# Two transformer layers with attention, windowed pooling, dense and mixture-of-experts feed-forward

A Trainium2 kernel in raw Bass, and a series of changes to it. Each change is traced through the code, then its result is given.

The sync engine streams weight units of 2048 columns from HBM into the six slots of `ring`: modulation, mixing and dense units in straight code, then two experts per turn of an `sp.Fori` loop with four turns. The scalar engine copies each mixing or feed-forward unit into one of three places of `w_hi`, the vector engine writes the remainder into `w_lo`, and the tensor engine forms each such product from three matmuls on the split operands. Each `slot_full` semaphore counts the loads into one slot, and `s_hi` and `s_lo` count the splits in each place. A load waits for the `lo` (for a modulation unit, the matmul) that last read its slot, and a `hi` waits for the matmuls that last read its place. Inside the loop the waits are computed from the turn, with 22 splits per place and turn.

## The kernel

This version passes the check below. Parts that the changes do not touch are left out, as marked.

~~~python
import concourse.bass as bass
from concourse import mybir
from contextlib import ExitStack
import numpy as np
P = 128
D = 1024
KD = D // P
DEPTH = 2
N_PROMPT, N_SAMPLE, PAST = 128, 256, 128
N = N_PROMPT + N_SAMPLE
NT = N // P
HD = 64
N_HEADS, N_KV = 8, 2
ATTN = N_HEADS * HD
KV_W = N_KV * HD
POOL_W = D - ATTN
WINDOWS = (2, 4, 8, 16)
NG = len(WINDOWS)
IN_COLS = ATTN + 2 * KV_W + POOL_W
FF = 2816
NF = FF // P
NE = 8
GRID_W = 64
THETA = 10000.0
EPS = 1e-6
SLOTS = 6
SPLIT = 3
UCOLS = 256
UNIT = KD * UCOLS
MODS = 6 * KD
ADA_UNITS = 6 * D // UCOLS
MIX_UNITS = 6 + D // UCOLS
GROUPS = NF // 2
FF_UNITS = 3 * GROUPS
ITEM = 6
NQ = ATTN // P
NQK = NQ + N_KV
PAD = max(WINDOWS) // 2
PADW = PAD + N_PROMPT + PAD + N_SAMPLE + PAD
SEQS = ((0, N_PROMPT), (N_PROMPT, N))
PADDED = (PAD, 2 * PAD + N_PROMPT)
UNITS = [(t, h) for t in range(NT) for h in range(N_HEADS)]
NU = len(UNITS)
C_ID, C_ONE, C_BLK, C_PERM, C_TRI = 0, P, 2 * P, 3 * P, 4 * P
C_IOTA = 5 * P
C_RANK = C_IOTA + N
C_SEL = C_RANK + NE
N_CONST = C_SEL + 2
M_COS, M_SIN, M_INV = 0, N_SAMPLE, 2 * N_SAMPLE
N_MTAB = M_INV + NG * N
# ... lines 51 to 79 left out
def build(nc, x_prompt, x_sample, cache_k, cache_v, c, c_ctx, norm1_w, norm2_w, ada_w, ada_b,
# ... lines 81 to 86 left out
    ALU = mybir.AluOpType
    ACT = mybir.ActivationFunctionType
    AX = mybir.AxisListType
    ds = bass.ds
    ctx = ExitStack()
    with ctx:
        def sb(name, shape, dt=f32):
            return ctx.enter_context(nc.sbuf_tensor(name, shape, dt))
        def sem(name):
            return ctx.enter_context(nc.semaphore(name))
# ... lines 97 to 120 left out
        def part(t, at, *dims):
            n = int(np.prod(dims))
            v = t[:, at:at + n]
            if len(dims) == 2:
                return v.rearrange("p (a b) -> p a b", a=dims[0])
            if len(dims) == 3:
                return v.rearrange("p (a b c) -> p a b c", a=dims[0], b=dims[1])
            return v
# ... lines 129 to 156 left out
        mtab = part(tables, 0, N_MTAB)
        pw = part(tables, N_MTAB, DEPTH * NG, P)
        bank = [ctx.enter_context(nc.psum_tensor(f"bank{i}", [P, 512], f32)) for i in range(8)]
        ident = const[:, C_ID:C_ID + P]
# ... lines 161 to 167 left out
        R_CTX, R_C, R_PS, R_QN, R_KN, R_END = 0, KD, 2 * KD, 2 * KD + DEPTH * NG, 2 * KD + DEPTH * NG + 2, 2 * KD + DEPTH * NG + 4
        def adab(l):
            return cols[:, 0, l * MODS:(l + 1) * MODS]
        def normw(n):
            a = DEPTH * MODS + (n % 2) * DEPTH * KD + (n // 2) * KD
            return cols[:, 0, a:a + KD]
        slot_full = [sem(f"slot_full{s}") for s in range(SLOTS)]
        A0 = [0, ADA_UNITS + MIX_UNITS + FF_UNITS]
        M0 = [a + ADA_UNITS for a in A0]
        F0 = [m + MIX_UNITS for m in M0]
        def slot(i):
            return ring[:, i % SLOTS, :]
        def block(i):
            return slot(i).rearrange("p (k n) -> p k n", k=KD)
        def loads(i):
            def n(u):
                for l in range(DEPTH):
                    if u == M0[l] + 2:
                        return 4
                    if u >= F0[l] and (l == 1 or u < F0[0] + FF_UNITS):
                        return 2 if (u - F0[l]) % 3 < 2 else 1
                return 1
            return sum(n(u) for u in range(i % SLOTS, i + 1, SLOTS))
        def wait_unit(eng, i, turns=0):
            if isinstance(turns, int):
                eng.wait_ge(slot_full[i % SLOTS], 16 * loads(i))
            else:
                per_turn = loads(i + 2 * FF_UNITS) - loads(i)
                eng.wait_ge(slot_full[i % SLOTS], turns * (16 * per_turn) + 16 * (loads(i) - per_turn))
        def order(i):
            return i - ADA_UNITS * (1 if i < A0[1] else 2)
        def split_count(sems, i, turns=0):
            n = order(i) // SPLIT + 1
            per_turn = 2 * FF_UNITS // SPLIT
            return sems[order(i) % SPLIT], n if isinstance(turns, int) else turns * per_turn + (n - per_turn)
        def hi_of(i):
            return w_hi[:, order(i) % SPLIT, :]
        def lo_of(i):
            return w_lo[:, order(i) % SPLIT, :]
        s_x, s_const, s_mtab, s_rows, s_pw, s_cache, s_router = map(
            sem, ("x_in", "const_in", "mtab_in", "rows_in", "pw_in", "cache_in", "router_in"))
        s_xt, s_xa, s_xv = sem("x_transposed"), sem("x_kept_act"), sem("x_kept_dve")
        s_colsT, s_cols, s_cond = sem("cols_transposed"), sem("cols_kept"), sem("cond_silu")
        s_pad = sem("pads_zeroed")
        s_dve, s_act, s_pool = sem("dve_step"), sem("act_step"), sem("pool_step")
        per = lambda name, n=DEPTH: [sem(f"{name}{i}") for i in range(n)]
        s_ada, s_mod, s_apk, s_apm = per("ada_done"), per("mod_ready"), per("ada_kept"), per("ada_summed")
        s_c0 = sem("cond_zeroed")
        s_hi, s_lo = per("weights_hi", SPLIT), per("weights_lo", SPLIT)
        s_naf, s_nhi = sem("norm_affine"), sem("norm_hi")
        s_nsq, s_nss, s_nvar, s_nstd, s_nt, s_nh = map(sem, (
# ... lines 219 to 232 left out
        S = {n: sem(f"ff_{n}") for n in ("first", "up", "silu", "mul", "tr", "g_hi", "g_lo", "down",
                                          "y_act", "y_dve", "back", "x_add")}
        def item(part, g, s, ns):
            return part * (ITEM * GROUPS) + ITEM * g + (s + 1) * (ITEM // ns)
        s_hnt, s_hna, s_hnv = sem("h_nat_transposed"), sem("h_nat_act"), sem("h_nat_dve")
        s_lg, s_dl, s_ed, s_sel, s_posd, s_route = map(sem, (
# ... lines 239 to 243 left out
        N_ROW_LOADS, N_CACHE_LOADS = 10, 3 * DEPTH
        def by_count(eng, e, body, none=False):
            n = eng.value_load(counts[:, e if isinstance(e, slice) else ds(e, 1)], min_val=0, max_val=N + 1)
            with eng.If(n <= P):
                body(1)
            with eng.Else():
                with eng.If(n <= 2 * P):
                    body(2)
                with eng.Else():
                    if not none:
                        body(3)
                    else:
                        with eng.If(n <= N):
                            body(3)
                        with eng.Else():
                            body(0)
        def gather_banks(ns):
            return (0, 2, 3) if ns < 3 else (0,)
        blockctx = ctx.enter_context(nc.Block())
        @blockctx.sync
        def _(sp):
            def free(i):
                u = i - SLOTS
                if u < 0:
                    return
                for l in range(DEPTH):
                    if A0[l] <= u < M0[l]:
                        sp.wait_ge(s_ada[l], u - A0[l] + 1)
                        return
                sp.wait_ge(*split_count(s_lo, u))
            def columns(i, w, a, n=UCOLS):
                free(i)
                sp.dma_start(block(i)[:, :, 0:n],
                             w[:, a:a + n].rearrange("(k p) n -> p k n", p=P)).then_inc(slot_full[i % SLOTS], 16)
            def ff_unit(i, j, w1, w3, w2):
                g, kind = j // 3, j % 3
                full = slot_full[i % SLOTS]
                if kind < 2:
                    dst = slot(i).rearrange("p (k m n) -> p k m n", k=KD // 2, m=2)
                    r = kind * (D // 2)
                    for m, w in enumerate((w1, w3)):
                        sp.dma_start(dst[:, :, m, :], w[r:r + D // 2, g * UCOLS:(g + 1) * UCOLS].rearrange(
                            "(k p) n -> p k n", p=P)).then_inc(full, 16)
                else:
                    sp.dma_start(slot(i).rearrange("p (f n) -> p f n", f=2),
                                 w2[g * 2 * P:(g + 1) * 2 * P, :].rearrange("(f p) n -> p f n", p=P)).then_inc(full, 16)
            for l in range(DEPTH):
                for u in range(ADA_UNITS):
                    columns(A0[l] + u, ada_w[l], u * UCOLS)
                m = M0[l]
                columns(m, w_in[l], 0)
                columns(m + 1, w_in[l], UCOLS)
                free(m + 2)
                dst = block(m + 2).rearrange("p k (g r n) -> p k g r n", g=N_KV, r=2)
                for g in range(N_KV):
                    src = w_in[l][:, ATTN + g * HD:ATTN + (g + 1) * HD].rearrange("(k p) n -> p k n", p=P)
                    for r in range(2):
                        sp.dma_start(dst[:, :, g, r, :], src).then_inc(slot_full[(m + 2) % SLOTS], 16)
                columns(m + 3, w_in[l], ATTN + 2 * KV_W)
                columns(m + 4, w_in[l], ATTN + 2 * KV_W + UCOLS)
                columns(m + 5, w_in[l], ATTN + KV_W, KV_W)
                for u in range(D // UCOLS):
                    columns(m + 6 + u, w_o[l], u * UCOLS)
                if l == 0:
                    for j in range(FF_UNITS):
                        free(F0[0] + j)
                        ff_unit(F0[0] + j, j, ffn_w1[0], ffn_w3[0], ffn_w2[0])
            with sp.Fori(1, NE // 2 + 1) as turn:
                for q in range(2):
                    w1, w3, w2 = (w[0, ds(2 * turn - 2 + q, 1)].rearrange("o k n -> (o k) n")
                                  for w in (moe_w1, moe_w3, moe_w2))
                    for j in range(FF_UNITS):
                        i = F0[1] + q * FF_UNITS + j
                        sp.wait_ge(*split_count(s_lo, i - SLOTS, turn))
                        ff_unit(i, j, w1, w3, w2)
            sp.wait_ge(s_ya, NT)
            sp.wait_ge(s_yv, NT)
            sp.dma_start(y_prompt[0], y_sb[:, 0, :]).then_inc(s_out, 16)
            sp.dma_start(y_sample[0].rearrange("(t p) d -> p t d", p=P), y_sb[:, 1:NT, :]).then_inc(s_out, 16)
            sp.wait_ge(s_out, 32)
            for l in range(DEPTH):
                sp.wait_ge(s_kv[l], 32)
        @blockctx.tensor
        def _(pe):
            mm, tr = nc.tensor.matmul, nc.tensor.transpose
            pe.wait_ge(s_const, 16)
# ... lines 330 to 339 left out
            def three(out, a_hi_, a_lo_, b_hi_, b_lo_, first, last):
                mm(out, a_hi_, b_hi_, start=first, stop=False)
                mm(out, a_hi_, b_lo_, start=False, stop=False)
                return mm(out, a_lo_, b_hi_, start=False, stop=last)
            def wait_split(i, turns=0):
                pe.wait_ge(*split_count(s_lo, i, turns))
            def split_block(t, i):
                return t(i).rearrange("p (k n) -> p k n", k=KD)
            def ada(l):
                if l == 1:
                    pe.wait_ge(S["x_add"], 6)
                if l == 0:
                    pe.wait_ge(s_cond, 1)
                    pe.wait_ge(s_xv, 4)
                    pe.wait_ge(s_xa, 4)
                for u in range(ADA_UNITS + 1):
                    if u < ADA_UNITS:
                        wait_unit(pe, A0[l] + u)
                        if u >= 2:
                            pe.wait_ge(s_apk[l], u - 1)
# ... lines 360 to 372 left out
            def norm(n):
                for k in range(KD):
                    pe.wait_ge(s_nsq, n * KD + k + 1)
                    last = mm(bank[0][:, 0:N], ones, hf[:, k, :], start=(k == 0), stop=(k == KD - 1))
                last.then_inc(s_nss, 1)
            def projections(l):
                m = M0[l]
                nchunk = NQK + NG + 1
                for j in range(nchunk + 3):
                    if j < nchunk:
                        u = m + j // 2
                        if j % 2 == 0:
                            wait_split(u)
                        wh, wl = split_block(hi_of, u), split_block(lo_of, u)
                        if 3 <= j < NQK + 3:
                            pe.wait_ge(s_sq[l], j - 2)
                        elif j >= NQK + 3:
                            pe.wait_ge(s_u[l], j - 2 - NQK)
                        n = slice(j % 2 * P, (j % 2 + 1) * P)
                        for k in range(KD):
                            if j == 0:
                                pe.wait_ge(s_nh, 2 * l * KD + k + 1)
                            last = three(bank[j % 3][:, 0:N], wh[:, k, n], wl[:, k, n], a_hi[:, k, :], a_lo[:, k, :],
                                         k == 0, k == KD - 1)
                        last.then_inc(s_proj[l], 1)
                    i = j - 1
                    if 0 <= i < NQK:
                        pe.wait_ge(s_sq[l], i + 1)
                        if i >= 2:
                            pe.wait_ge(s_var[l], i - 1)
                        mm(bank[3 + i % 2][:, 0:N], blocks, sq[:, i % 3, :], start=True, stop=True).then_inc(s_ss[l], 1)
                    i = j - 3
                    if 0 <= i < NQK:
                        pe.wait_ge(s_qn[l], i + 1)
                        if i >= 2:
                            pe.wait_ge(s_qk[l], i - 1)
                        mm(bank[5 + i % 2][:, 0:N_SAMPLE], perm, qn[:, i, N_PROMPT:N],
                           start=True, stop=True).then_inc(s_rot[l], 1)
                pe.wait_ge(s_vT[l], 1)
                for t in range(NT):
                    last = tr(bank[0][:, t * KV_W:(t + 1) * KV_W], vT[:, t * P:(t + 1) * P], ident)
                last.then_inc(s_vn[l], 1)
                pe.wait_ge(s_var[l], NQK)
                for g in range(N_KV):
                    last = tr(bank[3][:, g * P:(g + 1) * P], qn[:, NQ + g, 0:N_PROMPT], ident)
                last.then_inc(s_kt[l], 1)
                pe.wait_ge(s_cache, 16 * N_CACHE_LOADS)
                for g in range(N_KV):
                    last = tr(bank[4][:, g * P:(g + 1) * P], kc_nat[:, l, g * P:(g + 1) * P], ident)
                last.then_inc(s_kct[l], 1)
            def pooling(l):
                pe.wait_ge(s_pw, 16)
                for g in range(NG):
                    pe.wait_ge(s_d[l], g + 1)
                    if g == 0:
                        pe.wait_ge(s_av[l], NU // 2)
                    if g >= 2:
                        pe.wait_ge(s_pooled[l], g - 1)
                    mm(bank[g % 2][:, 0:N], pw[:, l * NG + g, :], diff[:, g, :],
                       start=True, stop=True).then_inc(s_pool_mm[l], 1)
            def attention(l):
# ... lines 434 to 437 left out
                for s in range(NU + 3):
# ... lines 439 to 453 left out
                    if 0 <= i < NU:
                        t, h = UNITS[i]
                        pe.wait_ge(s_pn[l], i + 1)
                        if i >= 2:
                            pe.wait_ge(s_ptk[l], i - 1)
                        for kt in range(1 if t == 0 else NT):
                            last = tr(bank[3 + i % 2][:, kt * P:(kt + 1) * P],
                                      probs[:, i % 3, kt * P:(kt + 1) * P], ident)
                        last.then_inc(s_pt[l], 1)
                    i = s - 3
                    if 0 <= i < NU:
# ... lines 465 to 469 left out
                        b = bank[5 + i // 2 % 2]
                        vs = [v_new[:, 0, :]] if t == 0 else [v_new[:, 1, :], v_new[:, 2, :], vc[:, l, :]]
                        for kt, v in enumerate(vs):
                            last = mm(b[a:a + HD, 0:P], v[:, g * HD:(g + 1) * HD],
# ... lines 474 to 476 left out
            def output(l):
                pe.wait_ge(s_pooled[l], NG)
                for d in range(KD):
                    i = M0[l] + 6 + d // 2
                    if d % 2 == 0:
                        wait_split(i)
                    if d >= 4:
                        pe.wait_ge(s_x1[l], d - 3)
                    wh, wl = split_block(hi_of, i), split_block(lo_of, i)
                    n = slice(d % 2 * P, (d % 2 + 1) * P)
                    for k in range(KD):
                        last = three(bank[2 + d % 4][:, 0:N], wh[:, k, n], wl[:, k, n], a_hi[:, k, :], a_lo[:, k, :],
                                     k == 0, k == KD - 1)
                    last.then_inc(s_wo[l], 1)
            def feed_forward(part, F, turns, ns):
                def down(g, s):
                    B = F + 3 * g + 2
                    if s == 0:
                        wait_split(B, turns)
                    pe.wait_ge(S["g_lo"], item(part, g, s, ns))
                    wh, wl = (t(B).rearrange("p (f n) -> p f n", f=2) for t in (hi_of, lo_of))
                    for f in range(2):
                        for a_, w_ in ((g_hi, wh), (g_hi, wl), (g_lo, wh)):
                            for half in range(2):
                                first = g == 0 and f == 0 and a_ is g_hi and w_ is wh
                                final = g == GROUPS - 1 and f == 1 and a_ is g_lo
                                last = mm(bank[6 - 2 * s + half][:, :], a_[:, f, :],
                                          w_[:, f, half * 512:(half + 1) * 512], start=first, stop=final)
                    last.then_inc(S["down"], ITEM // ns)
                before = None
                for g in range(GROUPS):
                    for s in range(ns):
                        for k in range(KD):
                            U = F + 3 * g + k // 4
                            if s == 0 and k % 4 == 0:
                                wait_split(U, turns)
                            wh, wl = (t(U).rearrange("p (k n) -> p k n", k=KD // 2)[:, k % 4, :]
                                      for t in (hi_of, lo_of))
                            tile = slice(s * P, (s + 1) * P)
                            last = three(bank[0][:, :], a_hi[:, k, tile], a_lo[:, k, tile], wh, wl,
                                         k == 0, k == KD - 1)
                            if k == 3 and s == ns - 1:
                                last.then_inc(S["first"], 1)
                        last.then_inc(S["up"], ITEM // ns)
                        if before:
                            down(*before)
                        pe.wait_ge(S["mul"], item(part, g, s, ns))
                        for f in range(2):
                            last = tr(bank[1][:, f * P:(f + 1) * P], g_nat[:, f * P:(f + 1) * P], ident)
                        last.then_inc(S["tr"], ITEM // ns)
                        before = (g, s)
                return lambda: down(*before)
            def dense():
                feed_forward(0, F0[0], 0, NT)()
                pe.wait_ge(S["y_act"], 1)
                pe.wait_ge(S["y_dve"], 1)
                for d in range(KD):
                    if d >= 4:
                        pe.wait_ge(S["x_add"], d - 3)
                    for t in range(NT):
                        last = tr(bank[4 + d % 4][:, t * P:(t + 1) * P], y_sb[:, t, d * P:(d + 1) * P], ident)
                    last.then_inc(S["back"], 1)
# ... lines 539 to 583 left out
            def scatter(e, ns, odd):
                pe.wait_ge(S["y_act"], e + 2)
                pe.wait_ge(S["y_dve"], e + 2)
                for d in range(KD):
                    if d >= 4:
                        pe.wait_ge(S["x_add"], e * KD + KD + d - 3)
                    for s in range(ns):
                        last = mm(bank[4 + d % 4][:, 0:N], y_sb[:, s, d * P:(d + 1) * P],
                                  gatedT[odd][:, s, :], start=(s == 0), stop=(s == ns - 1))
                    last.then_inc(S["back"], 1)
# ... lines 594 to 609 left out
            by_count(pe, slice(0, 1), lambda ns: gather(0, ns, gather_banks(1), 0))
            def expert(turn, q, ns):
                e = 2 * turn - 2 + q
                pe.wait_ge(s_gtk, e * ITEM + ITEM)
                last_down = feed_forward(e + 1, F0[1] + q * FF_UNITS, turn, ns)
                def then(ns_next):
                    if ns_next:
                        gather(e + 1, ns_next, gather_banks(ns), 1 - q)
                    last_down()
                    scatter(e, ns, q)
# ... lines 620 to 630 left out
        def _(act):
            A = nc.scalar.activation
            steps = [0]
            def step(ins):
                steps[0] += 1
                ins.then_inc(s_act, 1)
                act.wait_ge(s_act, steps[0])
            act.dma_start(x_nat[:, 0, :], x_prompt[0]).then_inc(s_x, 16)
            act.dma_start(x_nat[:, 1:NT, :], x_sample[0].rearrange("(t p) d -> p t d", p=P)).then_inc(s_x, 16)
            act.dma_start(const[:], const_tab).then_inc(s_const, 16)
            n_mod = DEPTH * MODS
            for dst, src in (
                    (rows[0:n_mod, 0, :], ada_b.rearrange("l (r c) -> (l r) c", c=P)),
                    (rows[n_mod:n_mod + DEPTH * KD, 0, :], norm1_w.rearrange("l (r c) -> (l r) c", c=P)),
                    (rows[n_mod + DEPTH * KD:P, 0, :], norm2_w.rearrange("l (r c) -> (l r) c", c=P)),
                    (rows[R_CTX:R_CTX + KD, 1, :], c_ctx.rearrange("(r c) -> r c", c=P)),
                    (rows[R_C:R_C + KD, 1, :], c[0].rearrange("(r c) -> r c", c=P)),
# ... lines 648 to 653 left out
            kcv = kc_nat.rearrange("p l (g r n) -> p l g r n", g=N_KV, r=2)
            for l in range(DEPTH):
                for r in range(2):
                    act.dma_start(kcv[:, l, :, r, :], cache_k[0, l]).then_inc(s_cache, 16)
# ... lines 658 to 660 left out
            for k in range(0, KD, 2):
                act.wait_ge(s_xt, k + 1)
                A(xT[:, k, :], bank[k][:, 0:N], ACT.Copy).then_inc(s_xa, 1)
            act.wait_ge(s_cols, 2)
            act.wait_ge(s_c0, 1)
            A(cond32[:, :, 0], cols[:, 1, R_CTX:R_CTX + KD], ACT.Silu)
            A(cond32[:, :, 1], cols[:, 1, R_C:R_C + KD], ACT.Silu).then_inc(s_cond, 1)
            def ada(l):
                for u in range(ADA_UNITS):
                    act.wait_ge(s_ada[l], u + 1)
                    if u >= 2:
                        act.wait_ge(s_apm[l], u - 1)
                    A(ada_part[:, u % 2, :], bank[4 + u % 2][:, 0:UCOLS], ACT.Copy).then_inc(s_apk[l], 1)
            def hi(i, freed, turns=0):
                wait_unit(act, i, turns)
                if freed:
                    act.wait_ge(*freed)
                A(hi_of(i), slot(i), ACT.Copy).then_inc(s_hi[order(i) % SPLIT], 1)
            def mix_hi(l, u):
                def used(l, v):
                    if v < 0:
                        return (S["first"], GROUPS) if v == -3 else ((S["up"], S["down"])[v + 2], ITEM * GROUPS)
                    return (s_proj[l], min(2 * v + 2, NQK + NG + 1)) if v < 6 else (s_wo[l], 2 * (v - 6) + 2)
                hi(M0[l] + u, used(l, u - 3) if u >= 3 or l == 1 else None)
            def norm(n):
                for k in range(KD):
                    if n == 0:
                        if k == 0:
                            act.wait_ge(s_xa, KD // 2)
                            act.wait_ge(s_xv, KD // 2)
                    elif n % 2 == 1:
                        act.wait_ge(s_x1[n // 2], k + 1)
                    else:
                        act.wait_ge(S["x_add"], k + 1)
                    A(hf[:, k, :], xT[:, k, :], ACT.Square).then_inc(s_nsq, 1)
                act.wait_ge(s_nvar, n + 1)
                A(rstd[:], rstd[:], ACT.Sqrt).then_inc(s_nstd, 1)
                sh = 0 if n % 2 == 0 else 3 * KD
                for k in range(KD + 1):
                    if k < KD:
# ... lines 701 to 705 left out
                    if k >= 1 and n < 3:
                        act.wait_ge(s_naf, n * KD + k)
                        A(a_hi[:, k - 1, :], hf[:, k - 1, :], ACT.Copy).then_inc(s_nhi, 1)
            def projections(l):
                for u in range(2):
                    mix_hi(l, u + 1)
                for j in range(NQK + 1):
                    if j < NQK:
                        act.wait_ge(s_proj[l], j + 1)
                        if j >= 3:
                            act.wait_ge(s_qn[l], j - 2)
                            act.wait_ge(s_ss[l], j - 2)
                        A(raw[:, j % 3, :], bank[j % 3][:, 0:N], ACT.Copy).then_inc(s_raw[l], 1)
                        A(sq[:, j % 3, :], bank[j % 3][:, 0:N], ACT.Square).then_inc(s_sq[l], 1)
                    if j >= 1:
                        act.wait_ge(s_var[l], j)
                        A(hr[:, (j - 1) % 2, :], hr[:, (j - 1) % 2, :], ACT.Sqrt).then_inc(s_std[l], 1)
                    if j in (1, 3, 5):
                        mix_hi(l, 3 + j // 2)
                act.wait_ge(s_pad, 1)
                for g in range(NG):
                    act.wait_ge(s_proj[l], NQK + g + 1)
                    for (a, b), at in zip(SEQS, PADDED):
                        last = A(upad[:, g, at:at + b - a], bank[(NQK + g) % 3][:, a:b], ACT.Copy)
                    last.then_inc(s_u[l], 1)
                act.wait_ge(s_proj[l], NQK + NG + 1)
                A(vT, bank[(NQK + NG) % 3][:, 0:N], ACT.Copy).then_inc(s_vT[l], 1)
                act.wait_ge(s_vn[l], 1)
                A(v_new, bank[0][:, 0:NT * KV_W].rearrange("p (t n) -> p t n", t=NT), ACT.Copy).then_inc(s_v[l], 1)
                act.wait_ge(s_kct[l], 1)
                A(kcT, bank[4][:, 0:N_KV * PAST].rearrange("p (g n) -> p g n", g=N_KV), ACT.Copy).then_inc(s_kck[l], 1)
                act.wait_ge(s_v[l], 1)
                act.dma_start(new_v[0, l].rearrange("s g n -> s (g n)"), v_new[:, 0, :]).then_inc(s_kv[l], 16)
                act.wait_ge(s_kn[l], 1)
                act.dma_start(new_k[0, l], k_nat[:, :, 0:HD]).then_inc(s_kv[l], 16)
                for u in range(3):
                    mix_hi(l, 6 + u)
            def attention(l):
                for s in range(NU + 4):
                    if s < NU:
                        n = N_PROMPT if UNITS[s][0] == 0 else N_SAMPLE + PAST
                        act.wait_ge(s_mx[l], s + 1)
                        if s >= 3:
# ... lines 749 to 752 left out
                    if 0 <= i < NU:
                        n = N_PROMPT if UNITS[i][0] == 0 else N_SAMPLE + PAST
                        act.wait_ge(s_pt[l], i + 1)
                        if i >= 2:
                            act.wait_ge(s_pv[l], i - 1)
                        A(probsT[:, i % 2, 0:n], bank[3 + i % 2][:, 0:n], ACT.Copy).then_inc(s_ptk[l], 1)
                    i = s - 4
                    if i >= 0 and i % 2 == 1:
                        t, h = UNITS[i]
                        act.wait_ge(s_pv[l], i + 1)
                        A(a_hi[:, h // 2, t * P:(t + 1) * P], bank[5 + i // 2 % 2][:, 0:P], ACT.Copy
                          ).then_inc(s_ah[l], 1)
            def pooling(l):
                for g in range(NG):
                    act.wait_ge(s_pool_mm[l], g + 1)
                    A(a_hi[:, NQ + g, :], bank[g % 2][:, 0:N], ACT.Copy,
                      scale=cols[:, 1, R_PS + l * NG + g:R_PS + l * NG + g + 1]).then_inc(s_pool_hi[l], 1)
            def group_hi(part, F, turns, g, kind):
                if kind < 2:
                    freed = (S["first"], part * GROUPS + g) if kind == 0 else (S["up"], item(part, g, -1, 1))
                else:
                    freed = (S["down"], item(part, g, -1, 1))
                if isinstance(part, int) and g == 0:
                    freed = (s_wo[0], (4, 6, 8)[kind])
                hi(F + 3 * g + kind, freed, turns)
            def feed_forward(part, F, turns, ns, late=False):
                n = ITEM // ns
                for g in range(GROUPS):
                    for s in range(ns):
                        if s == ns - 1 and g + 1 < GROUPS:
                            group_hi(part, F, turns, g + 1, 0)
                        act.wait_ge(S["up"], item(part, g, s, ns))
                        A(silu_h, bank[0][:, 0:UCOLS], ACT.Silu).then_inc(S["silu"], n)
                        if s == ns - 1 and g + 1 < GROUPS:
                            group_hi(part, F, turns, g + 1, 1)
                        if s == 0 and not (late and g == GROUPS - 1):
                            group_hi(part, F, turns, g, 2)
                        act.wait_ge(S["tr"], item(part, g, s, ns))
                        A(g_hi[:], bank[1][:, 0:UCOLS].rearrange("p (f n) -> p f n", f=2), ACT.Copy
                          ).then_inc(S["g_hi"], n)
            def keep_y(part, ns):
                act.wait_ge(S["down"], item(part, GROUPS - 1, ns - 1, ns))
                for s in range(ns):
                    last = A(y_sb[:, s, 0:512], bank[6 - 2 * s][:, :], ACT.Copy)
                last.then_inc(S["y_act"], 1)
            for l in range(DEPTH):
                ada(l)
                mix_hi(l, 0)
# ... lines 801 to 809 left out
                if l == 0:
                    group_hi(0, F0[0], 0, 0, 0)
                    group_hi(0, F0[0], 0, 0, 1)
                    feed_forward(0, F0[0], 0, NT)
                    keep_y(0, NT)
            for t in range(NT):
                act.wait_ge(s_hnt, 2 * t + 1)
                A(h_nat[:, t, 0:512], bank[2 * (t % 2)][:, :], ACT.Copy).then_inc(s_hna, 1)
            act.wait_ge(s_dl, 1)
            A(rsmall[:, 3, :], rsmall[:, 2, :], ACT.Exp).then_inc(s_ed, 1)
            act.wait_ge(s_route, 1)
            act.wait_ge(s_wo[1], KD)
            def gathered(e, ns, banks, odd, middle):
                for k in range(KD):
                    if k == KD // 2:
                        middle()
                    act.wait_ge(s_gd, e * KD + k + 1)
                    A(a_hi[:, k, 0:ns * P], bank[banks[k % len(banks)]][:, 0:ns * P], ACT.Copy).then_inc(s_ga, 1)
                for s in range(ns):
                    act.wait_ge(s_gt, e * ITEM + (s + 1) * (ITEM // ns))
# ... lines 830 to 834 left out
            def expert(turn, q, ns):
                e = 2 * turn - 2 + q
                F = F0[1] + q * FF_UNITS
                feed_forward(e + 1, F, turn, ns, late=(ns == 1))
                def then(ns_next):
                    def last_unit():
                        if ns == 1:
                            group_hi(e + 1, F, turn, GROUPS - 1, 2)
# ... lines 843 to 854 left out
            for t in range(NT):
                act.wait_ge(s_yt, 2 * t + 1)
                A(y_sb[:, t, 0:512], bank[2 * t][:, :], ACT.Copy).then_inc(s_ya, 1)
        @blockctx.gpsimd
        def _(pool):
            steps = [0]
            def step(ins):
                steps[0] += 1
                ins.then_inc(s_pool, 1)
                pool.wait_ge(s_pool, steps[0])
# ... lines 865 to 899 left out
        def _(dve):
            V = nc.vector
            steps = [0]
            def step(ins):
                steps[0] += 1
                ins.then_inc(s_dve, 1)
                dve.wait_ge(s_dve, steps[0])
# ... lines 907 to 913 left out
            def modulation(l):
                dve.wait_ge(s_apm[l], ADA_UNITS)
                step(V.tensor_tensor(mod[:, l, :, :], bank[3][:, 0:2 * MODS].rearrange("p (m c) -> p m c", c=2),
                                     adab(l).unsqueeze(2).to_broadcast((P, MODS, 2)), ALU.add))
# ... lines 918 to 927 left out
                dve.wait_ge(s_nstd, n + 1)
                step(V.reciprocal(rstd[:], rstd[:]))
                for k in range(KD):
                    V.tensor_tensor(hf[:, k, :], xT[:, k, :], rstd[:], ALU.mult).then_inc(s_nt, 1)
                if n < 3:
                    for k in range(KD):
                        dve.wait_ge(s_nhi, n * KD + k + 1)
                        V.tensor_tensor(a_lo[:, k, :], hf[:, k, :], a_hi[:, k, :].bitcast(f32), ALU.subtract
                                        ).then_inc(s_nh, 1)
            def lo(i, turns=0):
                dve.wait_ge(*split_count(s_hi, i, turns))
                V.tensor_tensor(lo_of(i), slot(i), hi_of(i).bitcast(f32), ALU.subtract
                                ).then_inc(s_lo[order(i) % SPLIT], 1)
            def projections(l):
                dve.wait_ge(s_mtab, 16)
                for u in range(2):
                    lo(M0[l] + u + 1)
                for j in range(NQK + 2):
                    if j < NQK:
                        dve.wait_ge(s_ss[l], j + 1)
                        if j >= 2:
                            dve.wait_ge(s_qn[l], j - 1)
                        V.tensor_scalar(hr[:, j % 2, :], bank[3 + j % 2][:, 0:N], 1.0 / HD, EPS,
                                        ALU.mult, ALU.add).then_inc(s_var[l], 1)
                    i = j - 1
                    if 0 <= i < NQK:
                        dve.wait_ge(s_std[l], i + 1)
                        step(V.reciprocal(hr[:, i % 2, :], hr[:, i % 2, :]))
                        dve.wait_ge(s_raw[l], i + 1)
                        w = (R_QN if i < NQ else R_KN) + l
                        V.scalar_tensor_tensor(qn[:, i, :], raw[:, i % 3, :], cols[:, 1, w:w + 1], hr[:, i % 2, :],
                                               ALU.mult, ALU.mult).then_inc(s_qn[l], 1)
                    if j in (2, 4, 6):
                        lo(M0[l] + 2 + j // 2)
                    i = j - 2
                    if 0 <= i < NQK:
                        dve.wait_ge(s_rot[l], i + 1)
                        step(V.tensor_tensor(rope_b[:, i % 2, :], bank[5 + i % 2][:, 0:N_SAMPLE],
                                             mtab[:, M_SIN:M_SIN + N_SAMPLE], ALU.mult))
                        dve.wait_ge(s_ra[l], i + 1)
                        V.tensor_tensor(qn[:, i, N_PROMPT:N], rope_a[:, i % 2, :], rope_b[:, i % 2, :],
                                        ALU.add).then_inc(s_qk[l], 1)
                dve.wait_ge(s_kt[l], 1)
                V.tensor_copy(k_nat[:], bank[3][:, 0:N_KV * P].rearrange("p (g n) -> p g n", g=N_KV)
                              ).then_inc(s_kn[l], 1)
                for u in range(3):
                    lo(M0[l] + 6 + u)
            def attention(l):
                for s in range(NU + 4):
                    if s < NU:
                        n = N_PROMPT if UNITS[s][0] == 0 else N_SAMPLE + PAST
                        dve.wait_ge(s_sc[l], s + 1)
                        a = att[:, s % 3, :]
# ... lines 981 to 983 left out
                    if 0 <= i < NU:
                        n = N_PROMPT if UNITS[i][0] == 0 else N_SAMPLE + PAST
                        dve.wait_ge(s_ex[l], i + 1)
                        a = att[:, i % 3, :]
# ... lines 988 to 997 left out
            def pooling(l):
                for g in range(NG):
                    dve.wait_ge(s_pool_hi[l], g + 1)
                    w = R_PS + l * NG + g
                    V.scalar_tensor_tensor(a_lo[:, NQ + g, :], bank[g % 2][:, 0:N], cols[:, 1, w:w + 1],
                                           a_hi[:, NQ + g, :].bitcast(f32), ALU.mult, ALU.subtract
                                           ).then_inc(s_pooled[l], 1)
            def add_x(src, ready, first, g, l, done, chunks=range(KD)):
                for d in chunks:
                    dve.wait_ge(ready, first + d + 1)
                    for q, (a, b) in enumerate(SEQS):
                        last = V.scalar_tensor_tensor(xT[:, d, a:b], src(d)[:, a:b], mod[:, l, g + d, q:q + 1],
                                                      xT[:, d, a:b], ALU.mult, ALU.add)
                    last.then_inc(done, 1)
            def feed_forward(part, F, turns, ns, late=False, halfway=None):
                n = ITEM // ns
                for g in range(GROUPS):
                    if g == GROUPS // 2 and halfway:
                        halfway()
                    for s in range(ns):
                        if s == ns - 1 and g + 1 < GROUPS:
                            lo(F + 3 * (g + 1), turns)
                        dve.wait_ge(S["silu"], item(part, g, s, ns))
                        V.tensor_tensor(g_nat, silu_h, bank[0][:, UCOLS:2 * UCOLS], ALU.mult).then_inc(S["mul"], n)
                        if s == ns - 1 and g + 1 < GROUPS:
                            lo(F + 3 * (g + 1) + 1, turns)
                        if s == 0 and not (late and g == GROUPS - 1):
                            lo(F + 3 * g + 2, turns)
                        dve.wait_ge(S["g_hi"], item(part, g, s, ns))
                        V.tensor_tensor(g_lo[:], bank[1][:, 0:UCOLS].rearrange("p (f n) -> p f n", f=2),
                                        g_hi[:].bitcast(f32), ALU.subtract).then_inc(S["g_lo"], n)
            def keep_y(part, ns):
                dve.wait_ge(S["down"], item(part, GROUPS - 1, ns - 1, ns))
                for s in range(ns):
                    last = V.tensor_copy(y_sb[:, s, 512:D], bank[7 - 2 * s][:, :])
                last.then_inc(S["y_dve"], 1)
            def routing():
                r = lambda i: rt[:, i, :, :]
                m = lambda i: rsmall[:, i, :]
                wide = lambda v: v.unsqueeze(2).to_broadcast((P, NT, NE))
# ... lines 1038 to 1044 left out
                def first_largest(x, largest, out):
                    step(V.reduce_max(largest, x, AX.X))
                    step(V.tensor_tensor(eq, x, wide(largest), ALU.is_equal))
                    step(V.tensor_tensor(key, eq, rk, ALU.mult))
                    step(V.reduce_max(m(5), key, AX.X))
                    step(V.tensor_tensor(out, key, wide(m(5)), ALU.is_equal))
# ... lines 1051 to 1082 left out
            def gathered(e, ns, banks, middle):
                for k in range(KD):
                    if k == KD // 2:
                        middle()
                    dve.wait_ge(s_ga, e * KD + k + 1)
                    V.tensor_tensor(a_lo[:, k, 0:ns * P], bank[banks[k % len(banks)]][:, 0:ns * P],
                                    a_hi[:, k, 0:ns * P].bitcast(f32), ALU.subtract).then_inc(s_gv, 1)
            def expert(turn, q, ns):
                e = 2 * turn - 2 + q
                F = F0[1] + q * FF_UNITS
                def next_one_hot():
                    dve.wait_ge(s_gt, e * ITEM + ITEM)
                    one_hot(e + 1, ds(e + 1, 1))
                feed_forward(e + 1, F, turn, ns, late=(ns == 1), halfway=next_one_hot)
                def then(ns_next):
                    def last_unit():
                        if ns == 1:
                            lo(F + FF_UNITS - 1, turn)
                    def add(chunks):
                        add_x(lambda d: bank[4 + d % 4], S["back"], e * KD + KD, 5 * KD, 1, S["x_add"], chunks)
# ... lines 1103 to 1143 left out
_INS = ("x_prompt", "x_sample", "cache_k", "cache_v", "c", "c_ctx", "norm1_w", "norm2_w", "ada_w", "ada_b",
        "w_in", "w_o", "q_norm_w", "k_norm_w", "pool_w", "pool_scale", "ffn_w1", "ffn_w3", "ffn_w2",
        "router_w", "router_b", "moe_w1", "moe_w3", "moe_w2")
_OUTS = ((1, N_PROMPT, D), (1, N_SAMPLE, D), (1, DEPTH, N_PROMPT, N_KV, HD), (1, DEPTH, N_PROMPT, N_KV, HD))
def kernel(**inputs):
# ... lines 1149 to 1153 left out
    for name in _INS + tuple(tables):
        a = np.ascontiguousarray(tables[name] if name in tables else inputs[name])
        arrays[f"in_{name}"] = a
        args.append(nc.dram_tensor(f"in_{name}", a.shape, mybir.dt.from_np(a.dtype), kind="ExternalInput").ap())
    for i, shape in enumerate(_OUTS):
        args.append(nc.dram_tensor(f"out_{i}", shape, mybir.dt.float32, kind="ExternalOutput").ap())
# ... lines 1160 to 1163 left out
~~~

## The check

Each version is built for the chip and then run in the instruction-level simulator with its race detector on. The run must end, and the outputs must be finite and agree with the reference within bounds. A version can fail by a data race (a PSUM bank conflict among them), a semaphore race, a deadlock, NaN or inf, wrong values, a read of memory that it has not written, or a refusal by the build. The simulator fills memory that was never written with NaN and refuses most reads of bytes that still belong to an earlier tile.

## Change 1, to the kernel above

~~~diff
--- before.py
+++ after.py
@@ -32,6 +32,8 @@
 MIX_UNITS = 6 + D // UCOLS
 GROUPS = NF // 2
 FF_UNITS = 3 * GROUPS
+LOADS = ([(0, 0), (0, 1)] + [(g + (k < 2), k) for g in range(GROUPS - 1) for k in range(3)]
+         + [(GROUPS - 1, 2)])
 ITEM = 6
 NQ = ATTN // P
 NQK = NQ + N_KV
@@ -185,7 +187,7 @@
                     if u == M0[l] + 2:
                         return 4
                     if u >= F0[l] and (l == 1 or u < F0[0] + FF_UNITS):
-                        return 2 if (u - F0[l]) % 3 < 2 else 1
+                        return 2 if LOADS[(u - F0[l]) % FF_UNITS][1] < 2 else 1
                 return 1
             return sum(n(u) for u in range(i % SLOTS, i + 1, SLOTS))
         def wait_unit(eng, i, turns=0):
@@ -194,16 +196,23 @@
             else:
                 per_turn = loads(i + 2 * FF_UNITS) - loads(i)
                 eng.wait_ge(slot_full[i % SLOTS], turns * (16 * per_turn) + 16 * (loads(i) - per_turn))
-        def order(i):
-            return i - ADA_UNITS * (1 if i < A0[1] else 2)
+        def split_no(i):
+            for l in range(DEPTH):
+                if M0[l] <= i < F0[l]:
+                    return i - (l + 1) * ADA_UNITS
+            l = 0 if i < A0[1] else 1
+            part, j = divmod(i - F0[l], FF_UNITS)
+            return F0[l] - (l + 1) * ADA_UNITS + part * FF_UNITS + LOADS[j][0] * 3 + LOADS[j][1]
+        def unit(F, g, kind):
+            return F + LOADS.index((g, kind))
         def split_count(sems, i, turns=0):
-            n = order(i) // SPLIT + 1
+            n = split_no(i) // SPLIT + 1
             per_turn = 2 * FF_UNITS // SPLIT
-            return sems[order(i) % SPLIT], n if isinstance(turns, int) else turns * per_turn + (n - per_turn)
+            return sems[split_no(i) % SPLIT], n if isinstance(turns, int) else turns * per_turn + (n - per_turn)
         def hi_of(i):
-            return w_hi[:, order(i) % SPLIT, :]
+            return w_hi[:, split_no(i) % SPLIT, :]
         def lo_of(i):
-            return w_lo[:, order(i) % SPLIT, :]
+            return w_lo[:, split_no(i) % SPLIT, :]
         s_x, s_const, s_mtab, s_rows, s_pw, s_cache, s_router = map(
             sem, ("x_in", "const_in", "mtab_in", "rows_in", "pw_in", "cache_in", "router_in"))
         s_xt, s_xa, s_xv = sem("x_transposed"), sem("x_kept_act"), sem("x_kept_dve")
@@ -276,7 +285,7 @@
                 sp.dma_start(block(i)[:, :, 0:n],
                              w[:, a:a + n].rearrange("(k p) n -> p k n", p=P)).then_inc(slot_full[i % SLOTS], 16)
             def ff_unit(i, j, w1, w3, w2):
-                g, kind = j // 3, j % 3
+                g, kind = LOADS[j]
                 full = slot_full[i % SLOTS]
                 if kind < 2:
                     dst = slot(i).rearrange("p (k m n) -> p k m n", k=KD // 2, m=2)
@@ -490,7 +499,7 @@
                     last.then_inc(s_wo[l], 1)
             def feed_forward(part, F, turns, ns):
                 def down(g, s):
-                    B = F + 3 * g + 2
+                    B = unit(F, g, 2)
                     if s == 0:
                         wait_split(B, turns)
                     pe.wait_ge(S["g_lo"], item(part, g, s, ns))
@@ -507,7 +516,7 @@
                 for g in range(GROUPS):
                     for s in range(ns):
                         for k in range(KD):
-                            U = F + 3 * g + k // 4
+                            U = unit(F, g, k // 4)
                             if s == 0 and k % 4 == 0:
                                 wait_split(U, turns)
                             wh, wl = (t(U).rearrange("p (k n) -> p k n", k=KD // 2)[:, k % 4, :]
@@ -675,7 +684,7 @@
                 wait_unit(act, i, turns)
                 if freed:
                     act.wait_ge(*freed)
-                A(hi_of(i), slot(i), ACT.Copy).then_inc(s_hi[order(i) % SPLIT], 1)
+                A(hi_of(i), slot(i), ACT.Copy).then_inc(s_hi[split_no(i) % SPLIT], 1)
             def mix_hi(l, u):
                 def used(l, v):
                     if v < 0:
@@ -774,7 +783,7 @@
                     freed = (S["down"], item(part, g, -1, 1))
                 if isinstance(part, int) and g == 0:
                     freed = (s_wo[0], (4, 6, 8)[kind])
-                hi(F + 3 * g + kind, freed, turns)
+                hi(unit(F, g, kind), freed, turns)
             def feed_forward(part, F, turns, ns, late=False):
                 n = ITEM // ns
                 for g in range(GROUPS):
@@ -937,7 +946,7 @@
             def lo(i, turns=0):
                 dve.wait_ge(*split_count(s_hi, i, turns))
                 V.tensor_tensor(lo_of(i), slot(i), hi_of(i).bitcast(f32), ALU.subtract
-                                ).then_inc(s_lo[order(i) % SPLIT], 1)
+                                ).then_inc(s_lo[split_no(i) % SPLIT], 1)
             def projections(l):
                 dve.wait_ge(s_mtab, 16)
                 for u in range(2):
@@ -1016,13 +1025,13 @@
                         halfway()
                     for s in range(ns):
                         if s == ns - 1 and g + 1 < GROUPS:
-                            lo(F + 3 * (g + 1), turns)
+                            lo(unit(F, g + 1, 0), turns)
                         dve.wait_ge(S["silu"], item(part, g, s, ns))
                         V.tensor_tensor(g_nat, silu_h, bank[0][:, UCOLS:2 * UCOLS], ALU.mult).then_inc(S["mul"], n)
                         if s == ns - 1 and g + 1 < GROUPS:
-                            lo(F + 3 * (g + 1) + 1, turns)
+                            lo(unit(F, g + 1, 1), turns)
                         if s == 0 and not (late and g == GROUPS - 1):
-                            lo(F + 3 * g + 2, turns)
+                            lo(unit(F, g, 2), turns)
                         dve.wait_ge(S["g_hi"], item(part, g, s, ns))
                         V.tensor_tensor(g_lo[:], bank[1][:, 0:UCOLS].rearrange("p (f n) -> p f n", f=2),
                                         g_hi[:].bitcast(f32), ALU.subtract).then_inc(S["g_lo"], n)
~~~

The change loads each feed-forward's weight units in the order of a new table `LOADS`, with `unit` giving a unit's ring place and `split_no` its `w_hi`/`w_lo` place. Two things are to be checked: whether every load in the `sp.Fori` loop waits for the `lo` of the unit last held in its `ring` slot, in every turn, and whether `wait_unit` counts all loads into a slot.

`sp.wait_ge(*split_count(s_lo, i - SLOTS, turn))` stays as it was, with `F0[1]` = 101 and 66 units a turn. For `i` = 101 it names mixing unit 95, `split_no` 47, so turn 1 waits for `s_lo[2]` >= 16 and turn 2 for 38. The 38th increment there is `split_no` 113, half (9, 0) of the second expert.

In turn 2 the load goes to slot 101 % 6 = 5, which last held unit 161. `LOADS[27]` is (9, 1), `split_no` 114, whose `lo` raises `s_lo[0]` to 39. The vector engine issues the `lo` of (9, 0), the product into `g_nat`, then the `lo` of (9, 1). The previous load, unit 166, waited for unit 160, again (9, 0). No wait covers (9, 1), so the DMA may overwrite slot 5 while that subtraction reads it: a data race.

`wait_unit` counts correctly: `loads` and `ff_unit` read one table, and slot 5 takes 11 units of two loads, 22, every turn.

Verdict: it fails with a data race.

Result: the version failed with a data race.

~~~text
RaceCondition: Single-core race (core 0)
WRITE(ring) without proper synchronization with prior op READ(ring) which is DVE instruction #714, but this WRITE is only synchronized with DVE instructions through #712. The current op is SDMA packets on HWDGE queue of SP (qSPDynamicHW) engines 0,1,2,3,4,5,6,7,8,9,10,11,12,13,14,15 (#239 on engine 0).
Prior Instruction I-20520 : DVE TensorTensor wait:S[weights_hi0]>=R[DVE_tmp_20517] out=[dt.float32r@w_lo_set:[[6144, 128], [1, 2048]]] in=[dt.float32@ring_set+10240:[[12288, 128], [1, 2048]], dt.float32@w_hi_set:[[6144, 128], [1, 2048]]] op=AluOpType.subtract  update:S[weights_lo0]++1
[cut]
~~~

## Change 2, to the kernel above

~~~diff
--- before.py
+++ after.py
@@ -32,6 +32,8 @@
 MIX_UNITS = 6 + D // UCOLS
 GROUPS = NF // 2
 FF_UNITS = 3 * GROUPS
+LOADS = ([(0, 0), (0, 1)] + [(g + (k < 2), k) for g in range(GROUPS - 1) for k in range(3)]
+         + [(GROUPS - 1, 2)])
 ITEM = 6
 NQ = ATTN // P
 NQK = NQ + N_KV
@@ -185,7 +187,7 @@
                     if u == M0[l] + 2:
                         return 4
                     if u >= F0[l] and (l == 1 or u < F0[0] + FF_UNITS):
-                        return 2 if (u - F0[l]) % 3 < 2 else 1
+                        return 2 if LOADS[(u - F0[l]) % FF_UNITS][1] < 2 else 1
                 return 1
             return sum(n(u) for u in range(i % SLOTS, i + 1, SLOTS))
         def wait_unit(eng, i, turns=0):
@@ -194,16 +196,23 @@
             else:
                 per_turn = loads(i + 2 * FF_UNITS) - loads(i)
                 eng.wait_ge(slot_full[i % SLOTS], turns * (16 * per_turn) + 16 * (loads(i) - per_turn))
-        def order(i):
-            return i - ADA_UNITS * (1 if i < A0[1] else 2)
+        def split_no(i):
+            for l in range(DEPTH):
+                if M0[l] <= i < F0[l]:
+                    return i - (l + 1) * ADA_UNITS
+            l = 0 if i < A0[1] else 1
+            part, j = divmod(i - F0[l], FF_UNITS)
+            return F0[l] - (l + 1) * ADA_UNITS + part * FF_UNITS + LOADS[j][0] * 3 + LOADS[j][1]
+        def unit(F, g, kind):
+            return F + LOADS.index((g, kind))
         def split_count(sems, i, turns=0):
-            n = order(i) // SPLIT + 1
+            n = split_no(i) // SPLIT + 1
             per_turn = 2 * FF_UNITS // SPLIT
-            return sems[order(i) % SPLIT], n if isinstance(turns, int) else turns * per_turn + (n - per_turn)
+            return sems[split_no(i) % SPLIT], n if isinstance(turns, int) else turns * per_turn + (n - per_turn)
         def hi_of(i):
-            return w_hi[:, order(i) % SPLIT, :]
+            return w_hi[:, split_no(i) % SPLIT, :]
         def lo_of(i):
-            return w_lo[:, order(i) % SPLIT, :]
+            return w_lo[:, split_no(i) % SPLIT, :]
         s_x, s_const, s_mtab, s_rows, s_pw, s_cache, s_router = map(
             sem, ("x_in", "const_in", "mtab_in", "rows_in", "pw_in", "cache_in", "router_in"))
         s_xt, s_xa, s_xv = sem("x_transposed"), sem("x_kept_act"), sem("x_kept_dve")
@@ -276,7 +285,7 @@
                 sp.dma_start(block(i)[:, :, 0:n],
                              w[:, a:a + n].rearrange("(k p) n -> p k n", p=P)).then_inc(slot_full[i % SLOTS], 16)
             def ff_unit(i, j, w1, w3, w2):
-                g, kind = j // 3, j % 3
+                g, kind = LOADS[j]
                 full = slot_full[i % SLOTS]
                 if kind < 2:
                     dst = slot(i).rearrange("p (k m n) -> p k m n", k=KD // 2, m=2)
@@ -308,6 +317,7 @@
                     for j in range(FF_UNITS):
                         free(F0[0] + j)
                         ff_unit(F0[0] + j, j, ffn_w1[0], ffn_w3[0], ffn_w2[0])
+            sp.wait_ge(*split_count(s_lo, F0[1] - 1))
             with sp.Fori(1, NE // 2 + 1) as turn:
                 for q in range(2):
                     w1, w3, w2 = (w[0, ds(2 * turn - 2 + q, 1)].rearrange("o k n -> (o k) n")
@@ -490,7 +500,7 @@
                     last.then_inc(s_wo[l], 1)
             def feed_forward(part, F, turns, ns):
                 def down(g, s):
-                    B = F + 3 * g + 2
+                    B = unit(F, g, 2)
                     if s == 0:
                         wait_split(B, turns)
                     pe.wait_ge(S["g_lo"], item(part, g, s, ns))
@@ -507,7 +517,7 @@
                 for g in range(GROUPS):
                     for s in range(ns):
                         for k in range(KD):
-                            U = F + 3 * g + k // 4
+                            U = unit(F, g, k // 4)
                             if s == 0 and k % 4 == 0:
                                 wait_split(U, turns)
                             wh, wl = (t(U).rearrange("p (k n) -> p k n", k=KD // 2)[:, k % 4, :]
@@ -675,7 +685,7 @@
                 wait_unit(act, i, turns)
                 if freed:
                     act.wait_ge(*freed)
-                A(hi_of(i), slot(i), ACT.Copy).then_inc(s_hi[order(i) % SPLIT], 1)
+                A(hi_of(i), slot(i), ACT.Copy).then_inc(s_hi[split_no(i) % SPLIT], 1)
             def mix_hi(l, u):
                 def used(l, v):
                     if v < 0:
@@ -774,7 +784,7 @@
                     freed = (S["down"], item(part, g, -1, 1))
                 if isinstance(part, int) and g == 0:
                     freed = (s_wo[0], (4, 6, 8)[kind])
-                hi(F + 3 * g + kind, freed, turns)
+                hi(unit(F, g, kind), freed, turns)
             def feed_forward(part, F, turns, ns, late=False):
                 n = ITEM // ns
                 for g in range(GROUPS):
@@ -937,7 +947,7 @@
             def lo(i, turns=0):
                 dve.wait_ge(*split_count(s_hi, i, turns))
                 V.tensor_tensor(lo_of(i), slot(i), hi_of(i).bitcast(f32), ALU.subtract
-                                ).then_inc(s_lo[order(i) % SPLIT], 1)
+                                ).then_inc(s_lo[split_no(i) % SPLIT], 1)
             def projections(l):
                 dve.wait_ge(s_mtab, 16)
                 for u in range(2):
@@ -1016,13 +1026,13 @@
                         halfway()
                     for s in range(ns):
                         if s == ns - 1 and g + 1 < GROUPS:
-                            lo(F + 3 * (g + 1), turns)
+                            lo(unit(F, g + 1, 0), turns)
                         dve.wait_ge(S["silu"], item(part, g, s, ns))
                         V.tensor_tensor(g_nat, silu_h, bank[0][:, UCOLS:2 * UCOLS], ALU.mult).then_inc(S["mul"], n)
                         if s == ns - 1 and g + 1 < GROUPS:
-                            lo(F + 3 * (g + 1) + 1, turns)
+                            lo(unit(F, g + 1, 1), turns)
                         if s == 0 and not (late and g == GROUPS - 1):
-                            lo(F + 3 * g + 2, turns)
+                            lo(unit(F, g, 2), turns)
                         dve.wait_ge(S["g_hi"], item(part, g, s, ns))
                         V.tensor_tensor(g_lo[:], bank[1][:, 0:UCOLS].rearrange("p (f n) -> p f n", f=2),
                                         g_hi[:].bitcast(f32), ALU.subtract).then_inc(S["g_lo"], n)
~~~

The change loads feed-forward weight units in the order of `LOADS`, renumbers them through `split_no` and `unit`, and adds one `s_lo` wait before the `sp.Fori` loop. Two things are to be checked: whether the new wait is reached by `s_lo` without needing a load behind it, and whether the first `SLOTS` loads of each turn wait for the `lo` of their slots' previous units.

`split_count(s_lo, F0[1] - 1)` is for unit 100, the last mixing unit, with `split_no` 100 - 48 = 52: `s_lo[1]` >= 18. The numbers of that place up to 52 are 1, 4, ..., 52, eighteen of them, and all belong to units that the lines above the wait load. Expert units start at `split_no` 53. The wait needs no later load, and it stands outside the loop, so it runs once.

Inside the loop the first six loads of a turn still name units 95 to 100, `split_no` 47 to 52, and each turn adds 22 per place. In turn 2 the waits therefore stand for 113 to 118 in number order. The slots hold units 161 to 166, which by `LOADS[27]` to `LOADS[32]` are 114, 112, 116, 117, 115, 118.

The first of them, `i` = 101, writes slot 5 after the `lo` of 113, while slot 5 holds 114. On the vector engine the `lo` of 113 is followed by the `g_nat` product and only then by the `lo` of 114. The load can overwrite `ring` during that read, which is a data race.

Verdict: it fails with a data race.

Result: the version failed with a data race.

~~~text
RaceCondition: Single-core race (core 0)
WRITE(ring) without proper synchronization with prior op READ(ring) which is DVE instruction #714, but this WRITE is only synchronized with DVE instructions through #712. The current op is SDMA packets on HWDGE queue of SP (qSPDynamicHW) engines 0,1,2,3,4,5,6,7,8,9,10,11,12,13,14,15 (#239 on engine 0).
Prior Instruction I-20521 : DVE TensorTensor wait:S[weights_hi0]>=R[DVE_tmp_20518] out=[dt.float32r@w_lo_set:[[6144, 128], [1, 2048]]] in=[dt.float32@ring_set+10240:[[12288, 128], [1, 2048]], dt.float32@w_hi_set:[[6144, 128], [1, 2048]]] op=AluOpType.subtract  update:S[weights_lo0]++1
[cut]
~~~

## Change 3, to the kernel above

~~~diff
--- before.py
+++ after.py
@@ -32,6 +32,8 @@
 MIX_UNITS = 6 + D // UCOLS
 GROUPS = NF // 2
 FF_UNITS = 3 * GROUPS
+LOADS = ([(0, 0), (0, 1)] + [(g + (k < 2), k) for g in range(GROUPS - 1) for k in range(3)]
+         + [(GROUPS - 1, 2)])
 ITEM = 6
 NQ = ATTN // P
 NQK = NQ + N_KV
@@ -185,7 +187,7 @@
                     if u == M0[l] + 2:
                         return 4
                     if u >= F0[l] and (l == 1 or u < F0[0] + FF_UNITS):
-                        return 2 if (u - F0[l]) % 3 < 2 else 1
+                        return 2 if LOADS[(u - F0[l]) % FF_UNITS][1] < 2 else 1
                 return 1
             return sum(n(u) for u in range(i % SLOTS, i + 1, SLOTS))
         def wait_unit(eng, i, turns=0):
@@ -194,16 +196,23 @@
             else:
                 per_turn = loads(i + 2 * FF_UNITS) - loads(i)
                 eng.wait_ge(slot_full[i % SLOTS], turns * (16 * per_turn) + 16 * (loads(i) - per_turn))
-        def order(i):
-            return i - ADA_UNITS * (1 if i < A0[1] else 2)
+        def split_no(i):
+            for l in range(DEPTH):
+                if M0[l] <= i < F0[l]:
+                    return i - (l + 1) * ADA_UNITS
+            l = 0 if i < A0[1] else 1
+            part, j = divmod(i - F0[l], FF_UNITS)
+            return F0[l] - (l + 1) * ADA_UNITS + part * FF_UNITS + LOADS[j][0] * 3 + LOADS[j][1]
+        def unit(F, g, kind):
+            return F + LOADS.index((g, kind))
         def split_count(sems, i, turns=0):
-            n = order(i) // SPLIT + 1
+            n = split_no(i) // SPLIT + 1
             per_turn = 2 * FF_UNITS // SPLIT
-            return sems[order(i) % SPLIT], n if isinstance(turns, int) else turns * per_turn + (n - per_turn)
+            return sems[split_no(i) % SPLIT], n if isinstance(turns, int) else turns * per_turn + (n - per_turn)
         def hi_of(i):
-            return w_hi[:, order(i) % SPLIT, :]
+            return w_hi[:, split_no(i) % SPLIT, :]
         def lo_of(i):
-            return w_lo[:, order(i) % SPLIT, :]
+            return w_lo[:, split_no(i) % SPLIT, :]
         s_x, s_const, s_mtab, s_rows, s_pw, s_cache, s_router = map(
             sem, ("x_in", "const_in", "mtab_in", "rows_in", "pw_in", "cache_in", "router_in"))
         s_xt, s_xa, s_xv = sem("x_transposed"), sem("x_kept_act"), sem("x_kept_dve")
@@ -276,7 +285,7 @@
                 sp.dma_start(block(i)[:, :, 0:n],
                              w[:, a:a + n].rearrange("(k p) n -> p k n", p=P)).then_inc(slot_full[i % SLOTS], 16)
             def ff_unit(i, j, w1, w3, w2):
-                g, kind = j // 3, j % 3
+                g, kind = LOADS[j]
                 full = slot_full[i % SLOTS]
                 if kind < 2:
                     dst = slot(i).rearrange("p (k m n) -> p k m n", k=KD // 2, m=2)
@@ -314,7 +323,10 @@
                                   for w in (moe_w1, moe_w3, moe_w2))
                     for j in range(FF_UNITS):
                         i = F0[1] + q * FF_UNITS + j
-                        sp.wait_ge(*split_count(s_lo, i - SLOTS, turn))
+                        if i - SLOTS < F0[1]:
+                            sp.wait_ge(*split_count(s_lo, i - SLOTS + 2 * FF_UNITS, turn - 1))
+                        else:
+                            sp.wait_ge(*split_count(s_lo, i - SLOTS, turn))
                         ff_unit(i, j, w1, w3, w2)
             sp.wait_ge(s_ya, NT)
             sp.wait_ge(s_yv, NT)
@@ -490,7 +502,7 @@
                     last.then_inc(s_wo[l], 1)
             def feed_forward(part, F, turns, ns):
                 def down(g, s):
-                    B = F + 3 * g + 2
+                    B = unit(F, g, 2)
                     if s == 0:
                         wait_split(B, turns)
                     pe.wait_ge(S["g_lo"], item(part, g, s, ns))
@@ -507,7 +519,7 @@
                 for g in range(GROUPS):
                     for s in range(ns):
                         for k in range(KD):
-                            U = F + 3 * g + k // 4
+                            U = unit(F, g, k // 4)
                             if s == 0 and k % 4 == 0:
                                 wait_split(U, turns)
                             wh, wl = (t(U).rearrange("p (k n) -> p k n", k=KD // 2)[:, k % 4, :]
@@ -675,7 +687,7 @@
                 wait_unit(act, i, turns)
                 if freed:
                     act.wait_ge(*freed)
-                A(hi_of(i), slot(i), ACT.Copy).then_inc(s_hi[order(i) % SPLIT], 1)
+                A(hi_of(i), slot(i), ACT.Copy).then_inc(s_hi[split_no(i) % SPLIT], 1)
             def mix_hi(l, u):
                 def used(l, v):
                     if v < 0:
@@ -774,7 +786,7 @@
                     freed = (S["down"], item(part, g, -1, 1))
                 if isinstance(part, int) and g == 0:
                     freed = (s_wo[0], (4, 6, 8)[kind])
-                hi(F + 3 * g + kind, freed, turns)
+                hi(unit(F, g, kind), freed, turns)
             def feed_forward(part, F, turns, ns, late=False):
                 n = ITEM // ns
                 for g in range(GROUPS):
@@ -937,7 +949,7 @@
             def lo(i, turns=0):
                 dve.wait_ge(*split_count(s_hi, i, turns))
                 V.tensor_tensor(lo_of(i), slot(i), hi_of(i).bitcast(f32), ALU.subtract
-                                ).then_inc(s_lo[order(i) % SPLIT], 1)
+                                ).then_inc(s_lo[split_no(i) % SPLIT], 1)
             def projections(l):
                 dve.wait_ge(s_mtab, 16)
                 for u in range(2):
@@ -1016,13 +1028,13 @@
                         halfway()
                     for s in range(ns):
                         if s == ns - 1 and g + 1 < GROUPS:
-                            lo(F + 3 * (g + 1), turns)
+                            lo(unit(F, g + 1, 0), turns)
                         dve.wait_ge(S["silu"], item(part, g, s, ns))
                         V.tensor_tensor(g_nat, silu_h, bank[0][:, UCOLS:2 * UCOLS], ALU.mult).then_inc(S["mul"], n)
                         if s == ns - 1 and g + 1 < GROUPS:
-                            lo(F + 3 * (g + 1) + 1, turns)
+                            lo(unit(F, g + 1, 1), turns)
                         if s == 0 and not (late and g == GROUPS - 1):
-                            lo(F + 3 * g + 2, turns)
+                            lo(unit(F, g, 2), turns)
                         dve.wait_ge(S["g_hi"], item(part, g, s, ns))
                         V.tensor_tensor(g_lo[:], bank[1][:, 0:UCOLS].rearrange("p (f n) -> p f n", f=2),
                                         g_hi[:].bitcast(f32), ALU.subtract).then_inc(S["g_lo"], n)
~~~

The change loads feed-forward weight units in `LOADS` order and, for each turn's first `SLOTS` loads, takes the `s_lo` wait from the previous turn's last units. Two things are to be checked: whether in the first turn these waits cover the `lo` of the mixing units in the `ring` slots, and whether in later turns they name the units that those slots last held.

For `i` = 101 to 106 the new branch names units 161 to 166, whose `split_no` are 114, 112, 116, 117, 115, 118. In turn 1, `turn - 1` lowers each count by 22, so the waits stand for 48, 46, 50, 51, 49, 52. The slots hold mixing numbers 47 to 52. `projections` issues the `lo` of 46 to 51 in number order, and the Trainium skill's "TensorE: Matmul & The Clock Gate" calls the vector queue strict FIFO. Thus 48 covers the first two loads, 50 the third, 51 the next two, and 52 is named itself. All these units are loaded before the loop, so no wait needs a later load.

In turn 2 the count for 114 is 22 + 39 - 22 = 39 on `s_lo[0]`. Units 161 to 166 lie 60 after 101 to 106, a multiple of `SLOTS`, so each wait names its own slot's unit. In the loop every kind keeps one place, since `3 * g` and the second expert's 33 drop out modulo 3, and its `lo` calls run in order of `g`. Later loads name unit `i - SLOTS` directly. Each `lo` waits for `s_hi`, so the scalar engine's read is over too.

Verdict: it passes the check.

Result: the version passed the check.

## Change 4, on top of change 3

~~~diff
--- before.py
+++ after.py
@@ -519,7 +519,7 @@
                 for g in range(GROUPS):
                     for s in range(ns):
                         for k in range(KD):
-                            U = unit(F, g, k // 4)
+                            U = F + 3 * g + k // 4
                             if s == 0 and k % 4 == 0:
                                 wait_split(U, turns)
                             wh, wl = (t(U).rearrange("p (k n) -> p k n", k=KD // 2)[:, k % 4, :]
~~~

The change computes `U`, the unit of the up-projection matmuls in the tensor engine's `feed_forward`, as `F + 3 * g + k // 4` instead of `unit(F, g, k // 4)`. Two things are to be checked: whether `hi_of(U)` and `lo_of(U)` are the places holding group `g`'s half `k // 4` for every `g`, and whether `wait_split(U, turns)` waits for that half's `lo`.

`hi_of(U)` and `lo_of(U)` take a ring position and look it up in `LOADS` through `split_no`. Positions 0 and 1 are (0, 0) and (0, 1), right for `g` = 0. For `g` >= 1, `LOADS[3 * g]` is (g, 1) and `LOADS[3 * g + 1]` is (g - 1, 2). In the dense part at `g` = 1 these are `split_no` 14 and 12, places 2 and 0, where the halves lie in places 1 and 2. The second half multiplies by split `w2` columns.

`wait_split(U, turns)` for `k` = 4 asks for the `lo` of (0, 2), already awaited by `down(0, 0)`. Place 0 is handed on by `freed = (S["down"], item(part, g, -1, 1))`, 6 for (1, 2). With `ns` = 3 each `down` adds 2, and `down(0, 2)`, run inside `g` = 1, `s` = 0, completes the 6. The scalar engine may then write (1, 2) into `w_hi` place 0, while the matmuls of `s` = 1, `k` = 4 to 7 still read it.

Nothing orders the two: a data race. The wrong weights are a second fault, but outputs are compared only after the run ends.

Verdict: it fails with a data race.

Result: the version failed with a data race.

~~~text
RaceCondition: Single-core race (core 0)
WRITE(w_hi) without proper synchronization with prior op READ(w_hi) which is PE instruction #1068, but this WRITE is only synchronized with PE instructions through #1051.
Prior Instruction I-2130 :  PE Matmult out=[dt.float32@bank0_set:[[512, 128], [1, 512]]] in=[dt.float32r@w_hi_set:[[6144, 128], [1, 512]], dt.float32r@a_lo_set+1664:[[3072, 128], [1, 128]]] start_tensor_calc=False stop_tensor_calc=False tile_size=(128, 128) tile_position=(0, 0) 
Current Instruction I-13374 : ACT Activation wait:S[ff_down]>=6 out=[dt.float32r@w_hi_set:[[6144, 128], [1, 2048]]] in=[dt.float32@ring_set+10240:[[12288, 128], [1, 2048]], 0, 1, 0] func=ActivationFunctionType.Copy  update:S[weights_hi0]++1
~~~

## Change 5, on top of change 3

~~~diff
--- before.py
+++ after.py
@@ -317,6 +317,7 @@
                     for j in range(FF_UNITS):
                         free(F0[0] + j)
                         ff_unit(F0[0] + j, j, ffn_w1[0], ffn_w3[0], ffn_w2[0])
+            sp.wait_ge(*split_count(s_lo, F0[1] - 1))
             with sp.Fori(1, NE // 2 + 1) as turn:
                 for q in range(2):
                     w1, w3, w2 = (w[0, ds(2 * turn - 2 + q, 1)].rearrange("o k n -> (o k) n")
@@ -519,7 +520,7 @@
                 for g in range(GROUPS):
                     for s in range(ns):
                         for k in range(KD):
-                            U = unit(F, g, k // 4)
+                            U = F + 3 * g + k // 4
                             if s == 0 and k % 4 == 0:
                                 wait_split(U, turns)
                             wh, wl = (t(U).rearrange("p (k n) -> p k n", k=KD // 2)[:, k % 4, :]
~~~

The change adds an `s_lo` wait for unit `F0[1] - 1` before the `sp.Fori` loop and computes the up-projection's `U` as `F + 3 * g + k // 4`. Two things are to be checked: whether the added wait is met without any load issued after it, and whether `U`, read through `split_no`, names the `w_hi`/`w_lo` place of group `g`'s half `k // 4`.

`sp.wait_ge(*split_count(s_lo, F0[1] - 1))` asks for `split_no` 52, so `s_lo[1]` >= 18. The eighteen numbers 1, 4, ..., 52 of that place belong to units up to 100, all loaded by the lines above. The loop's sixth load asks for the same count in turn 1: unit 166 gives 40 - 22 = 18. The wait needs no load behind it.

`U` is a position, and `split_no` turns position `3 * g + 1` into (g - 1, 2) once `g` >= 1. In the dense part, `F` = 34 and `g` = 1, the matmuls with `k` = 4 to 7 read `split_no` 12, place 0, the `w2` unit of group 0. The half (1, 1) is `split_no` 14, in place 2.

For the scalar engine place 0 is free once `S["down"]` reaches 6. The tensor engine issues `down(0, 2)`, the third step of 2, between `s` = 0 and `s` = 1 of group 1. From then on `hi` of (1, 2) may write `w_hi` place 0 while the up-projection of `s` = 1 reads it. No semaphore separates them, which is a data race; the wrong weights would show only when outputs are compared.

Verdict: it fails with a data race.

Result: the version failed with a data race.

~~~text
RaceCondition: Single-core race (core 0)
WRITE(w_hi) without proper synchronization with prior op READ(w_hi) which is PE instruction #1068, but this WRITE is only synchronized with PE instructions through #1051.
Prior Instruction I-2131 :  PE Matmult out=[dt.float32@bank0_set:[[512, 128], [1, 512]]] in=[dt.float32r@w_hi_set:[[6144, 128], [1, 512]], dt.float32r@a_lo_set+1664:[[3072, 128], [1, 128]]] start_tensor_calc=False stop_tensor_calc=False tile_size=(128, 128) tile_position=(0, 0) 
Current Instruction I-13375 : ACT Activation wait:S[ff_down]>=6 out=[dt.float32r@w_hi_set:[[6144, 128], [1, 2048]]] in=[dt.float32@ring_set+10240:[[12288, 128], [1, 2048]], 0, 1, 0] func=ActivationFunctionType.Copy  update:S[weights_hi0]++1
~~~

## Change 6, on top of change 3

~~~diff
--- before.py
+++ after.py
@@ -317,6 +317,7 @@
                     for j in range(FF_UNITS):
                         free(F0[0] + j)
                         ff_unit(F0[0] + j, j, ffn_w1[0], ffn_w3[0], ffn_w2[0])
+            sp.wait_ge(*split_count(s_lo, F0[1] - 1))
             with sp.Fori(1, NE // 2 + 1) as turn:
                 for q in range(2):
                     w1, w3, w2 = (w[0, ds(2 * turn - 2 + q, 1)].rearrange("o k n -> (o k) n")
~~~

The change makes the sync engine wait, once before the `sp.Fori` loop, for the `s_lo` count of unit `F0[1] - 1`. Two things are to be checked: whether that count is reached without any load issued after the wait, and whether the new wait and those inside the loop together keep every load behind the `lo` of the unit last held in its `ring` slot.

The new line waits for `s_lo[1]` >= 18: unit 100 has `split_no` 52, and 52 // 3 + 1 = 18. Place 1 receives numbers 1, 4, ..., 52, exactly eighteen, from units 25 to 100. Each of them is loaded by `columns` or `ff_unit` above the wait. Expert units begin at `split_no` 53, and 55 is the first in place 1. The scalar engine's `expert` stands behind `act.wait_ge(s_wo[1], KD)`, which needs the `lo` of unit 100, so no load behind the wait is needed for the count.

In turn 1 the loop's waits for `i` = 101 to 106 stand for `split_no` 48, 46, 50, 51, 49, 52, over slots holding 47 to 52. `projections` issues the `lo` of 46 to 51 in ascending order on the vector engine's in-order queue, so 48 covers 47 and 48, 50 covers 49, and 51 covers 50 and 51. Number 52 is awaited itself, now also before the first load.

The line runs once, so later turns rest on the loop: units 161 to 166 with `turn - 1` are the ones that slots 5, 0, 1, 2, 3, 4 last held. From `i` = 107 on, `i - SLOTS` is the slot's last unit. Every load follows its `lo`.

Verdict: it passes the check.

Result: the version passed the check.
